# A change to a kernel

A Trainium2 kernel in Tile. Each change is traced through the code before it is run; then its result is given, and at the end why.

## The inputs

From the reference program:

~~~python
D_MODEL = 1024
BATCH = 1
SEQ = 512
DEPTH = 2
DEC_BATCH = 8
DEC_SEQ = 1
PAST_LEN = 2048
PAGE_SIZE = 128
N_A_LAYERS = DEPTH // 2
N_B_LAYERS = DEPTH - N_A_LAYERS
HEAD_DIM = 64
N_HEADS = D_MODEL // HEAD_DIM
N_KV_HEADS = 4
GROUP = N_HEADS // N_KV_HEADS
ROT_DIM = HEAD_DIM // 4
ROPE_THETA = 500000.0
WINDOW = 128
BLOCK = 128
CONV_WIDTH = 3
FFN_HIDDEN = -(-8 * D_MODEL // (3 * 256)) * 256
PLE_DIM = 256
RMS_EPS = 1e-6
NEG_INF = -1e30
kernel_name = "yoco_shortconv_swa_sink_decoder_step"
_drawn_inputs = setup_inputs
def setup_inputs(seed: int = 0) -> dict:
    key = jax.random.key(seed)
    ks = iter(jax.random.split(key, 40))
    f32 = jnp.float32
    def nrm(shape, scale):
        return jax.random.normal(next(ks), shape, f32) * scale
    w_buf = min(WINDOW, PAST_LEN)
    qw = N_HEADS * HEAD_DIM
    kvw = N_KV_HEADS * HEAD_DIM
    return {
        "x_prompt": nrm((BATCH, SEQ, D_MODEL), 1.0),
        "x_sample": nrm((DEC_BATCH, DEC_SEQ, D_MODEL), 1.0),
        "state_conv": nrm((N_A_LAYERS, DEC_BATCH, CONV_WIDTH - 1, D_MODEL), 1.0),
        "cache_k_win": nrm((DEC_BATCH, w_buf, N_KV_HEADS, HEAD_DIM), 1.0),
        "cache_v_win": nrm((DEC_BATCH, w_buf, N_KV_HEADS, HEAD_DIM), 1.0),
        "p_prompt": nrm((DEPTH, BATCH, SEQ, PLE_DIM), 1.0),
        "p_sample": nrm((DEPTH, DEC_BATCH, DEC_SEQ, PLE_DIM), 1.0),
        "norm_mix_g": 1.0 + nrm((DEPTH, D_MODEL), 0.02),
        "norm_ffn_g": 1.0 + nrm((DEPTH, D_MODEL), 0.02),
        "norm_ple_g": 1.0 + nrm((DEPTH, D_MODEL), 0.02),
        "kv_norm_g": 1.0 + nrm((D_MODEL,), 0.02),
        "final_norm_g": 1.0 + nrm((D_MODEL,), 0.02),
        "conv_w_in": nrm((N_A_LAYERS, D_MODEL, 3 * D_MODEL), D_MODEL ** -0.5),
        "conv_w": nrm((N_A_LAYERS, CONV_WIDTH, D_MODEL), CONV_WIDTH ** -0.5),
        "conv_w_out": nrm((N_A_LAYERS, D_MODEL, D_MODEL), D_MODEL ** -0.5),
        "w_k": nrm((D_MODEL, kvw), D_MODEL ** -0.5),
        "w_v": nrm((D_MODEL, kvw), D_MODEL ** -0.5),
        "w_q": nrm((N_B_LAYERS, D_MODEL, qw), D_MODEL ** -0.5),
        "sinks": nrm((N_B_LAYERS, N_HEADS), 0.5),
        "w_o": nrm((N_B_LAYERS, qw, D_MODEL), qw ** -0.5),
        "ffn_w_gate": nrm((DEPTH, D_MODEL, FFN_HIDDEN), D_MODEL ** -0.5),
        "ffn_w_up": nrm((DEPTH, D_MODEL, FFN_HIDDEN), D_MODEL ** -0.5),
        "ffn_w_down": nrm((DEPTH, FFN_HIDDEN, D_MODEL), FFN_HIDDEN ** -0.5),
        "ple_w_proj": nrm((DEPTH, PLE_DIM, D_MODEL), PLE_DIM ** -0.5),
        "ple_w_gate": nrm((DEPTH, D_MODEL, D_MODEL), D_MODEL ** -0.5),
    }
def setup_inputs(seed=0):
    import zlib
    import numpy as np
    out = dict(_drawn_inputs(seed))
    spreads = {}
    factors = {'norm_ffn_g': 3.933,
     'norm_ple_g': 64.0,
     'kv_norm_g': 8.374,
     'final_norm_g': 7.779,
     'sinks': 24.807}
    for name, (base, spread) in spreads.items():
        noise = np.random.default_rng([zlib.crc32(name.encode()), seed]).standard_normal(out[name].shape)
        drawn = base * np.exp(spread * noise) if base else spread * noise
        out[name] = __import__('jax').numpy.asarray(drawn.astype(out[name].dtype))
    for name, factor in factors.items():
        out[name] = (out[name] * factor).astype(out[name].dtype)
    return out
~~~

## The kernel

This version passes the check below. Lines that stand in the diff are not repeated here, as marked.

~~~python
from contextlib import ExitStack
import numpy as np
import concourse.bacc as bacc
import concourse.bass as bass
import concourse.tile as tile
from concourse import mybir
from concourse.bass_utils import run_bass_kernel_spmd
F32 = mybir.dt.float32
F32R = mybir.dt.float32r
I32 = mybir.dt.int32
AF = mybir.ActivationFunctionType
ALU = mybir.AluOpType
AX = mybir.AxisListType
D = 1024
S = 512
NB = 8
T = S + NB
TH = T // 2
KD = D // 128
FF = 2816
MF = FF // 128
PLE = 256
KP = PLE // 128
HD = 64
NH = 16
NKV = 4
GR = NH // NKV
WIN = 128
PAST = 2048
ROT = 16
THETA = 500000.0
EPS = 1e-6
NEG = -1e30
N_MIX0, N_FFN0, N_PLE0, N_KV, N_MIX1, N_FFN1, N_PLE1, N_FIN = range(8)
def _program(nc, a, o):
    with tile.TileContext(nc) as tc, ExitStack() as ctx:
        cp = ctx.enter_context(tc.tile_pool(name="const", bufs=1))
        ap = ctx.enter_context(tc.tile_pool(name="acts", bufs=1))
        tp = ctx.enter_context(tc.tile_pool(name="temps", bufs=6))
# ... lines 40 to 47 stand in the diff
            G.dma_start(t, a[name])
# ... lines 49 to 72 stand in the diff
            return g8[:, k:k + 1] if n == N_MIX1 else gains[:, n, k:k + 1]
        def slot(tag, shape, dt, name):
            return ap.tile(shape, dt, tag=tag, name=name)
# ... lines 76 to 82 stand in the diff
                tag = DTAGS[i]
                i += 1
                w = 1 if tag[0] == "E" else 2
                t = slot(tag, [128, w, 2, T], F32R, f"{name}{tag}")
                out += [(t[:, q, 0, :], t[:, q, 1, :]) for q in range(w)]
            return out[:n]
        def split_to(pair, src):
            A.copy(pair[0], src)
            V.tensor_tensor(pair[1], src, pair[0].bitcast(F32), ALU.subtract)
# ... lines 92 to 151 stand in the diff
        def after(m, norm, nids, pairs):
            norm.add(m)
            for nid, pr in zip(nids, pairs):
# ... lines 155 to 171 stand in the diff
            w = [convw[:, q, j:j + 1] for q in range(3)]
            c = temp(f"c{j}")
            A.mul(c, u, w[2])
            V.scalar_tensor_tensor(c[:, 1:S], u[:, 0:S - 1], w[1], c[:, 1:S], ALU.mult, ALU.add)
            V.scalar_tensor_tensor(c[:, 2:S], u[:, 0:S - 2], w[0], c[:, 2:S], ALU.mult, ALU.add)
            V.scalar_tensor_tensor(c[:, S:], cstate[:, j, 1, :], w[1], c[:, S:], ALU.mult, ALU.add)
            V.scalar_tensor_tensor(c[:, S:], cstate[:, j, 0, :], w[0], c[:, S:], ALU.mult, ALU.add)
            G.tensor_copy(cs[:, j, :2 + NB], u[:, S - 2:])
            V.tensor_tensor(c, c, r, ALU.mult)
            pb = dense(a["w_in"][3 * j + 2], cx, f"pb{j}")
# ... lines 182 to 293 stand in the diff
                V.tensor_tensor_reduce(P[:, j, :w], ps[:, j, :w], mask[:, 256 - w:], 1.0, -3e38,
                                       ALU.add, ALU.max, mxs[:, j:j + 1])
            sk = sinkb[:, 8 * p + 4 * e:8 * p + 4 * e + 4]
            V.tensor_tensor(mxs, mxs, sk, ALU.max)
            nmx = sp.tile([128, 4], F32, tag="nmx", name=f"nmx{nm_}")
            V.tensor_scalar(nmx, mxs, -1.0, None, ALU.mult)
            es = sp.tile([128, 4], F32, tag="es", name=f"es{nm_}")
            V.tensor_tensor(es, sk, mxs, ALU.subtract)
            A.activation(es, es, AF.Exp)
            sm = sp.tile([128, 4], F32, tag="sm", name=f"sm{nm_}")
# ... lines 304 to 342 stand in the diff
            G.tensor_copy(ks[:, p, :, WIN], ksm[:, p, :])
        vc = slot("DP", [128, NB, 256], F32, "vc")
        nc.sync.dma_start(vc, a["vc"])
# ... lines 346 to 353 stand in the diff
            for j in range(4):
                for e in range(2):
                    rows = slice(e * HD, (e + 1) * HD)
                    c0 = 8 * p + 4 * e + j
                    G.tensor_copy(qe[rows, c0:c0 + 7 * 144 + 1:144], qsm[rows, 4 * p + j, :])
            for b in range(NB):
                TE.matmul(psx[:, :WIN + 1], qe[:, b * 128:(b + 1) * 128], ks[:, p, b, :WIN + 1],
                          start=(p == 0 and b == 0), stop=(p == 1 and b == NB - 1))
        mxs = sp.tile([128, 1], F32, tag="smx", name="smx")
        V.tensor_reduce(mxs, psx[:, :WIN + 1], AX.X, ALU.max)
        V.tensor_tensor(mxs, mxs, sinkr, ALU.max)
        nmx = sp.tile([128, 1], F32, tag="snm", name="snm")
        V.tensor_scalar(nmx, mxs, -1.0, None, ALU.mult)
# ... lines 367 to 385 stand in the diff
                          pts[:, b * 16 + 8 * p:b * 16 + 8 * p + 8], start=True, stop=True)
            nw = pts[:, 128:256].rearrange("p (b c) -> p b c", b=NB)[:, :, 8 * p:8 * p + 8]
            V.tensor_tensor(sov[:, p], nw, vsm[:, p, :].unsqueeze(2).broadcast_to([128, NB, 8]), ALU.mult)
        V.tensor_tensor(sov, sov, pso, ALU.add)
        for p, (oh, ol) in enumerate((o0, o1)):
            for e in range(2):
                rows = slice(e * HD, (e + 1) * HD)
# ... lines 393 to 399 stand in the diff
        fx = [xpair(k, f"fx1{k}") for k in range(KD)]
        nf = Norm("f1")
# ... lines 402 to 413 stand in the diff
    "kw": (128, 2, WIN + NB),
    "vw": (128, 2, WIN + NB),
    "kc": (128, 2, NB, WIN),
    "vc": (WIN - 1, NB, 256),
}
def _wtiles(w):
    kin, kout = w.shape[-2:]
    w = w.reshape(w.shape[:-2] + (kin // 128, 128, kout // 128, 128))
    n = w.ndim - 4
    return w.transpose(tuple(range(n)) + (n + 2, n + 1, n, n + 3))
def _fmajor(x):
    t, f = x.shape
    return x.reshape(t, f // 128, 128).transpose(2, 1, 0)
def _tables():
    half = ROT // 2
    inv = np.power(np.float64(THETA), -np.arange(half, dtype=np.float64) / half).astype(np.float32)
    pos = np.concatenate([np.arange(S), np.full(NB, PAST)]).astype(np.float32)
    ang = (pos[:, None] * inv[None, :]).astype(np.float64)
    cos, sin = np.cos(ang).astype(np.float32).T, np.sin(ang).astype(np.float32).T
    c = np.ones((128, T), np.float32)
    s = np.zeros((128, T), np.float32)
    for b in (0, HD):
        c[b:b + half], c[b + half:b + ROT] = cos, cos
        s[b:b + half], s[b + half:b + ROT] = -sin, sin
    q = np.arange(WIN)[:, None]
    k = np.arange(2 * WIN)[None, :]
    ok = (q + WIN - k >= 0) & (q + WIN - k <= WIN)
    return c, s, np.where(ok, 0.0, NEG).astype(np.float32)
def _layout(i):
    i = {k: np.asarray(v) for k, v in i.items()}
    r = {}
    r["xT"] = _fmajor(np.concatenate([i["x_prompt"][0], i["x_sample"][:, 0]], 0))
    r["pT"] = np.stack([_fmajor(np.concatenate([i["p_prompt"][l, 0], i["p_sample"][l, :, 0]], 0)) for l in range(2)])
    w_in = i["conv_w_in"][0].reshape(D, 3, KD, 128)[:, [1, 2, 0]]
    r["w_in"] = _wtiles(w_in.transpose(0, 2, 1, 3).reshape(D, 3 * D))
    r["w_out"] = _wtiles(i["conv_w_out"][0])
    r["w_gate"] = _wtiles(i["ffn_w_gate"])
    r["w_up"] = _wtiles(i["ffn_w_up"])
    r["w_down"] = _wtiles(i["ffn_w_down"])
    r["w_pgate"] = _wtiles(i["ple_w_gate"])
    r["w_proj"] = _wtiles(i["ple_w_proj"])
    r["w_k"] = _wtiles(i["w_k"])
    r["w_v"] = _wtiles(i["w_v"])
    wq = i["w_q"][0].reshape(D, 2, 2, GR, HD).transpose(0, 1, 3, 2, 4).reshape(D, D)
    r["w_q"] = _wtiles(wq)
    wo = i["w_o"][0].reshape(2, 2, GR, HD, D).transpose(0, 2, 1, 3, 4).reshape(D, D)
    r["w_o"] = _wtiles(wo)
    g = np.stack([i["norm_mix_g"][0], i["norm_ffn_g"][0], i["norm_ple_g"][0], i["kv_norm_g"],
                  i["norm_mix_g"][1], i["norm_ffn_g"][1], i["norm_ple_g"][1], i["final_norm_g"]])
    r["gains"] = g.reshape(8, KD, 128).transpose(2, 0, 1)
    r["convw"] = i["conv_w"][0].reshape(3, KD, 128).transpose(2, 0, 1)
    r["cstate"] = i["state_conv"][0].reshape(NB, 2, KD, 128).transpose(3, 2, 1, 0)
    r["kc"] = i["cache_k_win"].reshape(NB, WIN, 2, 128).transpose(3, 2, 0, 1)
    r["vc"] = i["cache_v_win"].reshape(NB, WIN, 256).transpose(1, 0, 2)
    r["sinkb"] = np.broadcast_to(i["sinks"][0], (128, NH))
    r["sinkr"] = np.tile(i["sinks"][0], NB).reshape(128, 1)
    r["ident"] = np.eye(128, dtype=np.float32)
    r["tabc"], r["tabs"], r["mask"] = _tables()
    return {k: np.ascontiguousarray(v) for k, v in r.items()}
def kernel(**inputs):
    arrays = _layout(inputs)
    nc = bacc.Bacc("TRN2", target_bir_lowering=False, num_devices=1)
    a = {k: nc.dram_tensor(f"in_{k}", v.shape, mybir.dt.from_np(v.dtype), kind="ExternalInput").ap()
         for k, v in arrays.items()}
    o = {k: nc.dram_tensor(f"out_{k}", s, F32, kind="ExternalOutput").ap() for k, s in _OUTS.items()}
    _program(nc, a, o)
    res = run_bass_kernel_spmd(nc, [{f"in_{k}": v for k, v in arrays.items()}], core_ids=[0]).results[0]
    res = {k: np.asarray(res[f"out_{k}"]) for k in _OUTS}
    y = res["y"].transpose(2, 1, 0).reshape(T, D)
    cs = res["cs"].transpose(2, 1, 0).reshape(2 + 2 * NB, D)
    kw = res["kw"].transpose(2, 1, 0).reshape(WIN + NB, NKV, HD)
    vw = res["vw"].transpose(2, 1, 0).reshape(WIN + NB, NKV, HD)
    ksw = res["kc"].transpose(2, 3, 1, 0).reshape(NB, WIN, NKV, HD)
    vsw = np.concatenate([res["vc"].transpose(1, 0, 2).reshape(NB, WIN - 1, NKV, HD), vw[WIN:][:, None]], 1)
    c = np.ascontiguousarray
    return (c(y[:S][None]), c(y[S:][:, None]), c(cs[:2][None, None]),
            c(np.stack([cs[2 + NB:], cs[2:2 + NB]], 1)[None]),
            c(kw[:WIN][None]), c(vw[:WIN][None]), c(ksw), c(vsw))
~~~

## The check

Each version is built for the chip and then run in the instruction-level simulator with its race detector on. The run must end, and the outputs must be finite and agree with the reference within bounds. A version can fail by a data race, a semaphore race, a deadlock, NaN or inf, wrong values, a read of memory that it has not written, or a refusal by the build. The simulator fills memory that was never written with NaN and refuses most reads of bytes that still belong to an earlier tile. Tile gives a tile its slot at its first write; tiles of one tag take their slots in the order in which the code first writes them, while other ready work may be reordered; a deadlock over slots is found when the kernel is built. The race detector takes semaphore waits and drains, with what follows from them, as order. Queue order serves between TensorE's matmuls and transposes, except in the row-tile case below; on another engine it does not order a compute instruction's write after an earlier compute instruction's read, whatever the distance. It also counts as data races, when nothing orders them, two engines on one PSUM bank and 32-partition quadrant, reads included; two matmuls from different row tiles of one tiling mode into one bank and quadrant; and two Pool instructions in which different Q7 cores both read or both write the same 16 partitions, the cores being counted from each operand's start partition. A wait on an engine's compute instruction covers its earlier compute instructions. Most reads of SBUF or PSUM bytes last written under another tensor's name are refused, padding included.

## Change 1, to the kernel above

~~~diff
--- before.py
+++ after.py
@@ -40,8 +40,8 @@
         sp = ctx.enter_context(tc.tile_pool(name="small", bufs=4))
         wr = ctx.enter_context(tc.tile_pool(name="wraw", bufs=3))
         wp = ctx.enter_context(tc.tile_pool(name="wpair", bufs=4))
-        pp = ctx.enter_context(tc.tile_pool(name="ps2", bufs=3, space=bass.MemoryType.PSUM))
-        pq = ctx.enter_context(tc.tile_pool(name="ps1", bufs=2, space=bass.MemoryType.PSUM))
+        pp = ctx.enter_context(tc.tile_pool(name="ps2", bufs=1, space=bass.MemoryType.PSUM))
+        pq = ctx.enter_context(tc.tile_pool(name="ps1", bufs=1, space=bass.MemoryType.PSUM))
         V, A, G, TE = nc.vector, nc.scalar, nc.gpsimd, nc.tensor
         def const(name, shape):
             t = cp.tile(shape, F32, tag=name, name=name)
@@ -49,24 +49,20 @@
             return t
         def temp(name, dt=F32, shape=None):
             return tp.tile(shape or [128, T], dt, tag="t", name=name)
+        banks = {"tags": "ABC", "i": 0}
         def ps2(name):
-            return pp.tile([128, 2, 512], F32, tag="ps2", name=name)
+            tags = banks["tags"]
+            banks["i"] += 1
+            return pp.tile([128, 2, 512], F32, tag=tags[banks["i"] % len(tags)], name=name)
+        def ps1(name, shape=None):
+            return pq.tile(shape or [128, 512], F32, tag="b", bufs=1, name=name)
         def halves(t):
             return t.rearrange("p (a c) -> p a c", a=2)
+        gains = const("gains", [128, 8, KD])
         h = [cp.tile([128, T], F32, tag=f"h{k}", name=f"h{k}") for k in range(KD)]
-        for k in range(KD):
-            (nc.sync if k % 2 == 0 else A).dma_start(h[k], a["xT"][:, k, :])
-        gains = const("gains", [128, 8, KD])
-        ones = cp.tile([128, 128], F32, tag="ones", name="ones")
+        nc.sync.dma_start(h[0], a["xT"][:, 0, :])
+        ones = cp.tile([128, 1], F32, tag="ones", name="ones")
         G.memset(ones, 1.0 / D)
-        convw = const("convw", [128, 3, KD])
-        cstate = const("cstate", [128, KD, 2, NB])
-        ident = const("ident", [128, 128])
-        tabc = const("tabc", [128, T])
-        tabs = const("tabs", [128, T])
-        mask = const("mask", [128, 2 * WIN])
-        sinkb = const("sinkb", [128, NH])
-        sinkr = const("sinkr", [128, 1])
         g8 = cp.tile([128, KD], F32, tag="g8", name="g8")
         V.tensor_scalar(g8, gains[:, N_MIX1, :], HD ** -0.5, None, ALU.mult)
         def gain(n, k):
@@ -76,7 +72,7 @@
         def xpair(i, name):
             t = slot(f"X{i}", [128, 2, T], F32R, name)
             return t[:, 0, :], t[:, 1, :]
-        DTAGS = ["D0", "D1", "E0", "E1"] + [f"D{i}" for i in range(3, 11)]
+        DTAGS = ["E2", "E3", "E4", "E5", "E0", "E1"] + [f"D{i}" for i in range(3, 11)]
         def dpairs(n, first, name):
             out, i = [], first
             while len(out) < n:
@@ -92,60 +88,89 @@
         def prep(pair, n, k):
             A.mul(pair[0], h[k], gain(n, k))
             V.scalar_tensor_tensor(pair[1], h[k], gain(n, k), pair[0].bitcast(F32), ALU.mult, ALU.subtract)
-        def wsplit(w, name):
+        def wsplit(w, name, step=8, dst=None):
             kt = w.shape[1]
             res = []
-            for k0 in range(0, kt, 8):
-                n = min(8, kt - k0)
+            for k0 in range(0, kt, step):
+                n = min(step, kt - k0)
                 raw = wr.tile([128, 8, 128], F32, tag="raw", name=f"{name}r{k0}")
                 nc.sync.dma_start(raw[:, :n], w[:, k0:k0 + n, :])
                 for q0 in range(0, n, 4):
                     q = min(4, n - q0)
-                    pr = wp.tile([128, 2, 4, 128], F32R, tag="pair", name=f"{name}p{k0 + q0}")
+                    if dst is None:
+                        pr = wp.tile([128, 2, 4, 128], F32R, tag="pair", name=f"{name}p{k0 + q0}")
+                    else:
+                        pr = dst[:, :, k0 + q0:k0 + q0 + q]
                     A.copy(pr[:, 0, :q], raw[:, q0:q0 + q])
                     V.tensor_tensor(pr[:, 1, :q], raw[:, q0:q0 + q], pr[:, 0, :q].bitcast(F32), ALU.subtract)
                     res += [(pr[:, 0, i, :], pr[:, 1, i, :]) for i in range(q)]
             return res
-        def dense(w, xs, name):
+        def dense(w, xs, name, mid=None, ws=None):
             ps = ps2(name)
-            ws = wsplit(w, name)
+            ws = ws or wsplit(w, name)
             n = len(ws)
             for k in range(n):
+                if mid and k == 5:
+                    mid()
                 (wh, wl), (xh, xl) = ws[k], xs[k]
                 for i, (l, r) in enumerate(((wh, xh), (wh, xl), (wl, xh))):
                     for c in range(2):
                         TE.matmul(ps[:, c, :TH], l, r[:, c * TH:(c + 1) * TH],
                                   start=(k == 0 and i == 0), stop=(k == n - 1 and i == 2))
             return ps[:, :, :TH]
+        def products(ps, ws, xs, cols, mid=None):
+            n = len(ws)
+            for k in range(n):
+                if mid and k == 5:
+                    mid()
+                (wh, wl), (xh, xl) = ws[k], xs[k]
+                for i, (l, r) in enumerate(((wh, xh), (wh, xl), (wl, xh))):
+                    TE.matmul(ps, l, r[:, cols], start=(k == 0 and i == 0), stop=(k == n - 1 and i == 2))
         class Norm:
-            def __init__(self, name):
-                self.name = name
+            def __init__(self, name, cols=slice(0, T), tag="r"):
+                self.name, self.cols, self.tag, self.n = name, cols, tag, 0
+                self.w = cols.stop - cols.start
                 self.acc = cp.tile([128, T], F32, tag="acc", name=f"acc{name}")
-                self.n = 0
             def add(self, k):
+                x, acc = h[k][:, self.cols], self.acc[:, :self.w]
                 if self.n == 0:
-                    A.activation(self.acc, h[k], AF.Square)
+                    A.activation(acc, x, AF.Square)
                 else:
-                    sq = temp(f"sq{self.name}{k}")
-                    A.activation(sq, h[k], AF.Square)
-                    V.tensor_tensor(self.acc, self.acc, sq, ALU.add)
+                    sq = temp(f"sq{self.name}{k}")[:, :self.w]
+                    A.activation(sq, x, AF.Square)
+                    V.tensor_tensor(acc, acc, sq, ALU.add)
                 self.n += 1
             def finish(self):
-                ms = ps2(f"ms{self.name}")
-                for c in range(2):
-                    TE.matmul(ms[:, c, :TH], ones, self.acc[:, c * TH:(c + 1) * TH], start=True, stop=True)
-                x = temp(f"x{self.name}")
-                V.tensor_scalar(halves(x), ms[:, :, :TH], EPS, None, ALU.add)
-                yi = temp(f"yi{self.name}", I32)
+                nm_, w = self.name, self.w
+                q = 104 if w == T else 52
+                nq = w // q
+                ms = ps1(f"ms{nm_}", [128, 16])
+                for c in range(nq):
+                    TE.matmul(ms[:q, c:c + 1], self.acc[:, c * q:(c + 1) * q], ones, start=True, stop=True)
+                x, yi, y, e = (sp.tile([128, 8], d, tag=f"n{i}", bufs=1, name=f"n{i}{nm_}")[:q, :nq]
+                               for i, d in enumerate((F32, I32, F32, F32)))
+                V.tensor_scalar(x, ms[:q, :nq], EPS, None, ALU.add)
                 V.tensor_scalar(yi, x.bitcast(I32), 1, None, ALU.logical_shift_right)
-                y = cp.tile([128, T], F32, tag="r", bufs=2, name=f"r{self.name}")
                 V.tensor_scalar(y.bitcast(I32), yi, -1.0, 1597463007.0, ALU.mult, ALU.add)
-                e = temp(f"e{self.name}")
                 for _ in range(3):
                     V.scalar_tensor_tensor(e, y, -0.5, y, ALU.mult, ALU.mult)
                     V.tensor_tensor(e, e, x, ALU.mult)
                     V.scalar_tensor_tensor(y, e, 1.5, y, ALU.add, ALU.mult)
-                return y
+                yr = sp.tile([128, 2, 8], F32R, tag="nr", bufs=1, name=f"nr{nm_}")
+                V.tensor_copy(yr[:q, 0, :nq], y)
+                V.tensor_tensor(yr[:q, 1, :nq], y, yr[:q, 0, :nq].bitcast(F32), ALU.subtract)
+                r = self.r = cp.tile([128, T], F32, tag=self.tag, name=f"r{nm_}")
+                n0 = min(nq, 4)
+                for lo, hi, tag in ((0, n0, "o"), (n0, nq, "b")):
+                    if lo == hi:
+                        continue
+                    ps = pq.tile([128, 512], F32, tag=tag, name=f"rb{nm_}{lo}")
+                    for c in range(lo, hi):
+                        for i in range(2):
+                            TE.matmul(ps[:, (c - lo) * q:(c - lo + 1) * q],
+                                      yr[:q, i, c:c + 1].broadcast_to([q, 128]), identr[:q, :q],
+                                      start=(i == 0), stop=(i == 1))
+                    A.copy(r[:, lo * q:hi * q], ps[:, :(hi - lo) * q])
         def resid(m, ps, norm, nid, pair):
             V.tensor_tensor(halves(h[m]), halves(h[m]), ps, ALU.add)
             after(m, norm, nid, pair)
@@ -155,17 +180,34 @@
                 prep(pr[m], nid, m)
         cx = [xpair(k, f"cx{k}") for k in range(KD)]
         nm = Norm("c")
+        prep(cx[0], N_MIX0, 0)
+        w00 = wsplit(a["w_in"][0], "w00", 4)
+        for k in range(1, KD):
+            nc.sync.dma_start(h[k], a["xT"][:, k, :])
+        for k in range(1, KD):
+            prep(cx[k], N_MIX0, k)
+        ident = const("ident", [128, 128])
+        identr = cp.tile([128, 128], F32R, tag="identr", name="identr")
+        A.copy(identr, ident)
+        convw = const("convw", [128, 3, KD])
+        cstate = const("cstate", [128, KD, 2, NB])
+        tabc = const("tabc", [128, T])
+        tabs = const("tabs", [128, T])
+        mask = const("mask", [128, 2 * WIN])
+        sinkb = const("sinkb", [128, NH])
+        sinkr = const("sinkr", [128, 1])
         for k in range(KD):
-            after(k, nm, (N_MIX0,), (cx,))
-        r = nm.finish()
-        r2 = temp("r2")
-        V.tensor_tensor(r2, r, r, ALU.mult)
+            nm.add(k)
         cs = cp.tile([128, KD, 2 + 2 * NB], F32, tag="cs", name="cs")
         G.tensor_copy(cs[:, :, 2 + NB:], cstate[:, :, 1, :])
         yx = dpairs(KD, 0, "y")
         for j in range(KD):
-            pc = dense(a["w_in"][3 * j], cx, f"pc{j}")
-            px_ = dense(a["w_in"][3 * j + 1], cx, f"px{j}")
+            pc = dense(a["w_in"][3 * j], cx, f"pc{j}", ws=w00 if j == 0 else None)
+            px_ = dense(a["w_in"][3 * j + 1], cx, f"px{j}", nm.finish if j == 0 else None)
+            if j == 0:
+                r = nm.r
+                r2 = cp.tile([128, T], F32, tag="r2", name="r2")
+                V.tensor_tensor(r2, r, r, ALU.mult)
             u = temp(f"u{j}")
             V.tensor_tensor(halves(u), px_, halves(r2), ALU.mult)
             V.tensor_tensor(halves(u), pc, halves(u), ALU.mult)
@@ -182,112 +224,116 @@
             V.tensor_tensor(halves(c), pb, halves(c), ALU.mult)
             split_to(yx[j], c)
         nc.sync.dma_start(o["cs"], cs)
-        def ffn_ple(i, fx, nf, nids_next, pairs_next, norm_next):
-            r = nf.finish()
+        def ffn(i, fx, nf):
             dp = slot("DP", [128, KP, 2, T], F32R, f"p{i}")
             pe = [(dp[:, q, 0, :], dp[:, q, 1, :]) for q in range(KP)]
+            hid = dpairs(MF, 0, f"hid{i}")
+            for m in range(MF):
+                pg = dense(a["w_gate"][i, m], fx, f"g{i}{m}", nf.finish if m == 0 else None)
+                t = temp(f"tg{i}{m}")
+                V.tensor_tensor(halves(t), pg, halves(nf.r), ALU.mult)
+                A.activation(t, t, AF.Silu)
+                pu = dense(a["w_up"][i, m], fx, f"u{i}{m}")
+                u = temp(f"tu{i}{m}")
+                V.tensor_tensor(halves(u), pu, halves(nf.r), ALU.mult)
+                V.tensor_tensor(u, t, u, ALU.mult)
+                split_to(hid[m], u)
             for q in range(KP):
                 pt = temp(f"pt{i}{q}")
                 nc.sync.dma_start(pt, a["pT"][i, :, q, :])
                 split_to(pe[q], pt)
-            hid = dpairs(MF, 0, f"hid{i}")
-            for m in range(MF):
-                pg = dense(a["w_gate"][i, m], fx, f"g{i}{m}")
-                t = temp(f"tg{i}{m}")
-                V.tensor_tensor(halves(t), pg, halves(r), ALU.mult)
-                A.activation(t, t, AF.Silu)
-                pu = dense(a["w_up"][i, m], fx, f"u{i}{m}")
-                u = temp(f"tu{i}{m}")
-                V.tensor_tensor(halves(u), pu, halves(r), ALU.mult)
-                V.tensor_tensor(u, t, u, ALU.mult)
-                split_to(hid[m], u)
             px = [xpair(k, f"px{i}{k}") for k in range(KD)]
             nq = Norm(f"q{i}")
             for m in range(KD):
                 pd = dense(a["w_down"][i, m], hid, f"d{i}{m}")
                 resid(m, pd, nq, ((N_PLE0, N_PLE1)[i],), (px,))
-            r = nq.finish()
-            pairs = pairs_next()
-            nn = Norm(norm_next)
-            for m in range(KD):
-                pg = dense(a["w_pgate"][i, m], px, f"pg{i}{m}")
-                t = temp(f"tq{i}{m}")
-                V.tensor_tensor(halves(t), pg, halves(r), ALU.mult)
-                A.activation(t, t, AF.Sigmoid)
-                pj = dense(a["w_proj"][i, m], pe, f"pj{i}{m}")
-                V.tensor_tensor(halves(t), pj, halves(t), ALU.mult)
-                V.tensor_tensor(h[m], h[m], t, ALU.add)
-                after(m, nn, nids_next, pairs)
-            return pairs, nn
+            return px, pe, nq
         fx = [xpair(k, f"fx0{k}") for k in range(KD)]
         nf = Norm("f0")
         for m in range(KD):
             po = dense(a["w_out"][m], yx, f"po{m}")
             resid(m, po, nf, (N_FFN0,), (fx,))
-        (kx, mx), nk = ffn_ple(0, fx, nf, (N_KV, N_MIX1),
-                               lambda: (dpairs(KD, 0, "kx"), dpairs(KD, 5, "mx")), "k")
-        r = nk.finish()
+        px, pe, nq = ffn(0, fx, nf)
+        kx, mx = dpairs(KD, 0, "kx"), dpairs(KD, 7, "mx")
+        nk = Norm("k")
+        for m in range(KD):
+            pg = dense(a["w_pgate"][0, m], px, f"pg0{m}", nq.finish if m == 0 else None)
+            t = temp(f"tq0{m}")
+            V.tensor_tensor(halves(t), pg, halves(nq.r), ALU.mult)
+            A.activation(t, t, AF.Sigmoid)
+            pj = dense(a["w_proj"][0, m], pe, f"pj0{m}")
+            V.tensor_tensor(halves(t), pj, halves(t), ALU.mult)
+            V.tensor_tensor(h[m], h[m], t, ALU.add)
+            after(m, nk, (N_KV, N_MIX1), (kx, mx))
         dp = slot("DP", [128, 2, T], F32, "rope")
         cr, sr = dp[:, 0, :], dp[:, 1, :]
-        V.tensor_tensor(cr, tabc, r, ALU.mult)
-        V.tensor_tensor(sr, tabs, r, ALU.mult)
         shuf = list(range(8, 16)) + list(range(0, 8)) + list(range(16, 32))
         ksm = cp.tile([128, 2, NB], F32, tag="ksm", name="ksm")
         vsm = cp.tile([128, 2, NB], F32, tag="vsm", name="vsm")
         qsm = cp.tile([128, 8, NB], F32, tag="qsm", name="qsm")
-        def rope(ps, name):
+        def rope(ps, name, t=None):
             q = temp(f"{name}a")
             V.stream_shuffle(halves(q), ps, shuf)
             V.tensor_tensor(q, q, sr, ALU.mult)
-            t = temp(f"{name}b")
+            t = temp(f"{name}b") if t is None else t
             V.tensor_tensor(halves(t), ps, halves(cr), ALU.mult)
             V.tensor_tensor(t, t, q, ALU.add)
             return t
-        kk = dpairs(2, 9, "kk")
+        def dup(dst, src, e):
+            nc.sync.dma_start(dst[(1 - e) * HD:(2 - e) * HD].bitcast(F32), src[e * HD:(e + 1) * HD].bitcast(F32))
+        def ksplit(p, tag, t):
+            kt = slot(tag, [128, 2, 2, T], F32R, f"kk{p}")
+            for e in range(2):
+                rows = slice(e * HD, (e + 1) * HD)
+                A.copy(kt[rows, e, 0], t[rows])
+                V.tensor_tensor(kt[rows, e, 1], t[rows], kt[rows, e, 0].bitcast(F32), ALU.subtract)
+                dup(kt[:, e], kt[:, e], e)
+            return kt
+        kt32 = []
         for p in range(2):
-            t = rope(dense(a["w_k"][p], kx, f"k{p}"), f"k{p}")
+            pk = dense(a["w_k"][p], kx, f"k{p}", nk.finish if p == 0 else None)
+            if p == 0:
+                r = nk.r
+                V.tensor_tensor(cr, tabc, r, ALU.mult)
+                V.tensor_tensor(sr, tabs, r, ALU.mult)
+            t = rope(pk, f"k{p}", cp.tile([128, T], F32, tag="k32", name="k32") if p else None)
             nc.sync.dma_start(o["kw"][:, p, :], t[:, S - WIN:])
             G.tensor_copy(ksm[:, p, :], t[:, S:])
-            split_to(kk[p], t)
-        vt = []
+            kt32.append(t)
+        vv = slot("D9", [128, 2, 2, 4, 128], F32R, "vv")
         for p in range(2):
             pv = dense(a["w_v"][p], kx, f"v{p}")
-            t = cp.tile([128, T], F32, tag="vt", bufs=2, name=f"vt{p}")
+            t = temp(f"vt{p}")
             V.tensor_tensor(halves(t), pv, halves(r), ALU.mult)
             nc.sync.dma_start(o["vw"][:, p, :], t[:, S - WIN:])
             G.tensor_copy(vsm[:, p, :], t[:, S:])
-            vt.append(t)
-        def vpad(p, tag):
-            t = slot(tag, [128, 2, 4, 2, 128], F32R, f"vp{p}")
-            G.memset(t[:, :, :, 0, HD:].bitcast(F32), 0.0)
-            G.memset(t[:, :, :, 1, :HD].bitcast(F32), 0.0)
-            ps = pq.tile([128, 4, 128], F32, tag="ps1", name=f"vps{p}")
+            ps = ps1(f"vps{p}", [128, 4, 128])
             for n in range(4):
-                TE.transpose(ps[:, n, :], vt[p][:, n * 128:(n + 1) * 128], ident)
-            for e in range(2):
-                c = slice(e * HD, (e + 1) * HD)
-                A.copy(t[:, 0, :, e, c], ps[:, :, c])
-                V.tensor_tensor(t[:, 1, :, e, c], ps[:, :, c], t[:, 0, :, e, c].bitcast(F32), ALU.subtract)
-            return t
+                TE.transpose(ps[:, n, :], t[:, n * 128:(n + 1) * 128], ident)
+            A.copy(vv[:, p, 0], ps)
+            V.tensor_tensor(vv[:, p, 1], ps, vv[:, p, 0].bitcast(F32), ALU.subtract)
+        kk0 = ksplit(0, "D8", kt32[0])
         qx = [None] * 8
         def qtile(t_):
-            qx[t_] = xpair(t_, f"q{t_}")
+            qx[t_] = q2 = slot(f"X{t_}", [128, 2, T], F32R, f"q{t_}")
             t = rope(dense(a["w_q"][t_], mx, f"q{t_}"), f"q{t_}")
             G.tensor_copy(qsm[:, t_, :], t[:, S:])
-            split_to(qx[t_], t)
-        def unit(p, n, e, vp, pv):
-            rows = slice(e * HD, (e + 1) * HD)
+            lo = temp(f"qlo{t_}", F32R)
+            for e in range(2):
+                rows = slice(e * HD, (e + 1) * HD)
+                A.copy(q2[rows, e], t[rows])
+                V.tensor_tensor(lo[rows], t[rows], q2[rows, e].bitcast(F32), ALU.subtract)
+                dup(q2[:, e], lo, e)
+        def unit(p, n, e, kt, po, rc):
             nk_ = 1 if n == 0 else 2
             kc = slice(max(n - 1, 0) * 128, (n + 1) * 128)
             w = nk_ * 128
             nm_ = f"{p}{n}{e}"
-            ps = pp.tile([128, 4, 256], F32, tag="ps2", name=f"s{nm_}")
+            ps = pp.tile([128, 4, 256], F32, tag="C", name=f"s{nm_}")
             for j in range(4):
-                qh, ql = qx[4 * p + j]
-                kh, kl = kk[p]
-                for i, (l, r_) in enumerate(((qh, kh), (qh, kl), (ql, kh))):
-                    TE.matmul(ps[:, j, :w], l[rows, n * 128:(n + 1) * 128], r_[rows, kc],
-                              start=(i == 0), stop=(i == 2))
+                for i in range(2):
+                    TE.matmul(ps[:, j, :w], qx[4 * p + j][:, e, n * 128:(n + 1) * 128], kt[:, e, i, kc],
+                              start=(i == 0), stop=(i == 1))
             P = slot(f"E{e}", [128, 4, 256], F32, f"P{nm_}")
             mxs = sp.tile([128, 4], F32, tag="mxs", name=f"mxs{nm_}")
             for j in range(4):
@@ -304,39 +350,46 @@
             for j in range(4):
                 A.activation(P[:, j, :w], P[:, j, :w], AF.Exp, bias=nmx[:, j:j + 1], accum_out=sm[:, j:j + 1])
             V.tensor_tensor(sm, sm, es, ALU.add)
-            V.reciprocal(sm, sm)
+            V.reciprocal(rc[:, :, e], sm)
+            PT = [slot(f"E{2 + 2 * e + i}", [128, 2, 512], F32R, f"PT{nm_}{i}") for i in range(2)]
+            for c in range(nk_):
+                pt = ps1(f"pt{nm_}{c}")
+                for j in range(4):
+                    TE.transpose(pt[:, j * 128:(j + 1) * 128], P[:, j, c * 128:(c + 1) * 128], ident)
+                A.copy(PT[0][:, c], pt)
+                V.tensor_tensor(PT[1][:, c], pt, PT[0][:, c].bitcast(F32), ALU.subtract)
             for j in range(4):
-                V.tensor_scalar(P[:, j, :w], P[:, j, :w], sm[:, j:j + 1], None, ALU.mult)
-            pt = ps2(f"pt{nm_}")
-            for c in range(nk_):
+                for c in range(nk_):
+                    b = n - nk_ + 1 + c
+                    for i, (x, y) in enumerate(((0, 0), (0, 1), (1, 0))):
+                        TE.matmul(po[:, j, e], PT[x][:, c, j * 128:(j + 1) * 128],
+                                  vv[:, p, y, b, e * HD:(e + 1) * HD],
+                                  start=(c == 0 and i == 0), stop=(c == nk_ - 1 and i == 2))
+        def attn(p, kt, oh, ol):
+            for n in range(4):
+                po = pq.tile([128, 4, 2, HD], F32, tag="o", bufs=1, name=f"po{p}{n}")
+                rc = sp.tile([128, 4, 2], F32, tag="rc", name=f"rc{p}{n}")
+                for e in range(2):
+                    unit(p, n, e, kt, po, rc)
+                on = cp.tile([128, 4, 2, HD], F32, tag="on", name=f"on{p}{n}")
+                V.tensor_tensor(on.rearrange("p j e d -> p (j e) d"), po.rearrange("p j e d -> p (j e) d"),
+                                rc.rearrange("p j e -> p (j e)").unsqueeze(2).broadcast_to([128, 8, HD]), ALU.mult)
+                ot = ps1(f"ot{p}{n}", [128, 4, 128])
                 for j in range(4):
-                    TE.transpose(pt[:, c, j * 128:(j + 1) * 128], P[:, j, c * 128:(c + 1) * 128], ident)
-            PT = slot(f"D{e}", [128, 2, 2, 512], F32R, f"PT{nm_}")
-            A.copy(PT[:, 0, :nk_], pt[:, :nk_])
-            V.tensor_tensor(PT[:, 1, :nk_], pt[:, :nk_], PT[:, 0, :nk_].bitcast(F32), ALU.subtract)
-            for c in range(nk_):
-                b = n - nk_ + 1 + c
-                for i, (x, y) in enumerate(((0, 0), (0, 1), (1, 0))):
-                    TE.matmul(pv, vp[:, x, b, e, :], PT[:, y, c, :],
-                              start=(e == 0 and c == 0 and i == 0), stop=(e == 1 and c == nk_ - 1 and i == 2))
-        def attn(p, vp, oh, ol):
-            for n in range(4):
-                pv = pq.tile([128, 512], F32, tag="ps1", name=f"pv{p}{n}")
-                for e in range(2):
-                    unit(p, n, e, vp, pv)
-                pv4 = pv.rearrange("p (j c) -> p j c", j=4)
+                    TE.transpose(ot[:, j], on[:, j].rearrange("p e d -> p (e d)"), ident)
                 c = slice(n * 128, (n + 1) * 128)
-                A.copy(oh[:, :, c], pv4)
-                V.tensor_tensor(ol[:, :, c], pv4, oh[:, :, c].bitcast(F32), ALU.subtract)
+                A.copy(oh[:, :, c], ot)
+                V.tensor_tensor(ol[:, :, c], ot, oh[:, :, c].bitcast(F32), ALU.subtract)
         def otiles(p, th, tl):
             return slot(th, [128, 4, T], F32R, f"oh{p}"), slot(tl, [128, 4, T], F32R, f"ol{p}")
         for t_ in range(4):
             qtile(t_)
-        vp0 = vpad(0, "D9")
+        banks["tags"] = "AB"
         o0 = otiles(0, "D3", "D10")
-        attn(0, vp0, *o0)
+        attn(0, kk0, *o0)
         for t_ in range(4, 8):
             qtile(t_)
+        kk1 = ksplit(1, "D4", kt32[1])
         ks = slot("D7", [128, 2, NB, WIN + 2], F32, "ks")
         for p in range(2):
             nc.sync.dma_start(ks[:, p, :, :WIN], a["kc"][:, p, :, :])
@@ -346,8 +399,7 @@
         nc.sync.dma_start(o["kc"], ks[:, :, :, 1:WIN + 1])
         nc.sync.dma_start(o["vc"], vc[1:])
         o1 = otiles(1, "D5", "D6")
-        vp1 = vpad(1, "D4")
-        psx = pq.tile([128, 512], F32, tag="ps1", name="psx")
+        psx = ps1("psx")
         for p in range(2):
             qe = slot(f"X{p}", [128, NB * 128], F32, f"qe{p}")
             G.memset(qe, 0.0)
@@ -367,19 +419,18 @@
         es = sp.tile([128, 1], F32, tag="ses", name="ses")
         A.activation(es, sinkr, AF.Exp, bias=nmx)
         sm = sp.tile([128, 1], F32, tag="ssm", name="ssm")
-        P = temp("sP")
+        P = slot("X2", [128, T], F32, "sP")
         A.activation(P[:, :WIN + 1], psx[:, :WIN + 1], AF.Exp, bias=nmx, accum_out=sm)
         V.tensor_tensor(sm, sm, es, ALU.add)
         V.reciprocal(sm, sm)
         V.tensor_scalar(P[:, :WIN + 1], P[:, :WIN + 1], sm, None, ALU.mult)
-        pst = pq.tile([128, 512], F32, tag="ps1", name="pst")
+        pst = ps1("pst")
         TE.transpose(pst[:, :128], P[:, :128], ident)
         TE.matmul(pst[:, 128:256], P[:, WIN:WIN + 1].broadcast_to([128, 128]), ident, start=True, stop=True)
-        pts = temp("sPT")
+        pts = slot("X3", [128, 2, T], F32, "sPT")[:, 0, :]
         V.tensor_copy(pts[:, :256], pst[:, :256])
-        pso = pq.tile([128, 2, NB, 8], F32, tag="ps1", name="pso")
-        so = temp("so")
-        sov = so[:, :2 * NB * 8].rearrange("p (g b c) -> p g b c", g=2, b=NB)
+        pso = ps1("pso", [128, 2, NB, 8])
+        sov = cp.tile([128, 2, NB, 8], F32, tag="so", name="so")
         for p in range(2):
             for b in range(NB):
                 TE.matmul(pso[:, p, b, :], vc[:, b, p * 128:(p + 1) * 128],
@@ -393,7 +444,7 @@
                 src = sov[rows, p, :, 4 * e:4 * e + 4].rearrange("p b j -> p j b")
                 A.copy(oh[rows, :, S:], src)
                 V.tensor_tensor(ol[rows, :, S:], src, oh[rows, :, S:].bitcast(F32), ALU.subtract)
-        attn(1, vp1, *o1)
+        attn(1, kk1, *o1)
         for m in range(KD):
             po = dense(a["w_o"][m, :, 0:4], [(o0[0][:, j], o0[1][:, j]) for j in range(4)], f"o0{m}")
             V.tensor_tensor(halves(h[m]), halves(h[m]), po, ALU.add)
@@ -402,12 +453,37 @@
         for m in range(KD):
             po = dense(a["w_o"][m, :, 4:8], [(o1[0][:, j], o1[1][:, j]) for j in range(4)], f"o1{m}")
             resid(m, po, nf, (N_FFN1,), (fx,))
-        _, ny = ffn_ple(1, fx, nf, (), lambda: (), "y")
-        r = ny.finish()
-        for k in range(KD):
-            t = temp(f"y{k}")
-            V.scalar_tensor_tensor(t, h[k], gain(N_FIN, k), r, ALU.mult, ALU.mult)
-            nc.sync.dma_start(o["y"][:, k, :], t)
+        banks["tags"] = "ABC"
+        px, pe, nq = ffn(1, fx, nf)
+        wg = []
+        for m in range(KD):
+            t = slot(f"D{3 + m}", [128, 2, KD, 128], F32R, f"wg{m}")
+            wg.append([(t[:, 0, k], t[:, 1, k]) for k in range(KD)])
+            wsplit(a["w_pgate"][1, m], f"wg{m}", dst=t)
+        wj = []
+        for m in range(0, KD, 2):
+            t = slot(f"E{m // 2}", [128, 2, 2, KP, 128], F32R, f"wj{m}")
+            for q in range(2):
+                wsplit(a["w_proj"][1, m + q], f"wj{m + q}", dst=t[:, q])
+                wj.append([(t[:, q, 0, k], t[:, q, 1, k]) for k in range(KP)])
+        for cols in (slice(0, 312), slice(312, T)):
+            w = cols.stop - cols.start
+            ny = Norm(f"y{w}", cols, "k32")
+            for m in range(KD):
+                ps = ps2(f"pg1{m}{w}")
+                products(ps[:, 0, :w], wg[m], px, cols, nq.finish if m == 0 and cols.start == 0 else None)
+                t = temp(f"tq1{m}{w}")[:, :w]
+                V.tensor_tensor(t, ps[:, 0, :w], nq.r[:, cols], ALU.mult)
+                A.activation(t, t, AF.Sigmoid)
+                products(ps[:, 1, :w], wj[m], pe, cols)
+                V.tensor_tensor(t, ps[:, 1, :w], t, ALU.mult)
+                V.tensor_tensor(h[m][:, cols], h[m][:, cols], t, ALU.add)
+                ny.add(m)
+            ny.finish()
+            for k in range(KD):
+                t = temp(f"y{k}{w}")[:, :w]
+                V.scalar_tensor_tensor(t, h[k][:, cols], gain(N_FIN, k), ny.r[:, :w], ALU.mult, ALU.mult)
+                nc.sync.dma_start(o["y"][:, k, cols], t)
 _OUTS = {
     "y": (128, KD, T),
     "cs": (128, KD, 2 + 2 * NB),
~~~

### Trace

1. Hunks in diff order.
- Pools: `ps2` has bufs=1 with tags A, B, C; `ps1` has tags "b" and "o".
- Constants: `ones` shrinks to [128,1], most constants load later, `identr` is new.
- DTAGS: D0 and D1 become E2 to E5.
- `wsplit` gains `step` and `dst`; `dense` gains `mid` and `ws`; `products` is new.
- Norm: column sums on TensorE, Newton steps on [104,5] or [52,6]/[52,4], broadcast through `identr`.
- ffn: split out of `ffn_ple`; `pe` is loaded later.
- K/V/Q: `ksplit`, `vv`, `dup` DMAs, K=128 score products.
- unit/attn: probabilities stay unnormalised, output has queries on partitions, then a transpose.
- Sample step: tiles in X2 and X3, PSUM "b".
- Tail: weights pre-split into D3–D10 and E0–E3, columns handled as 312 + 208.

2. PSUM. Each [128,2,512] F32 tile takes two banks, so A, B, C take 6; "b" and "o" take one each. Total 8 of 8. The unit's [128,4,256] is 4096 B, which is C's size. While `banks["tags"] = "AB"`, projections stay off C. It fits.

3. SBUF, bytes per partition padded to 32. const: h 16640, gains 256, ones 32, convw 96, cstate 512, ident and identr 1024, tabc and tabs 4160, mask 1024, sinkb/sinkr/g8 128, acc/r/r2/k32 8320, cs 576, ksm/vsm/qsm 384, on 2048, so 512: 35712. acts: X 33280, DP 8320, E0–E5 24960, D3–D10 66560: 133120. temps 12480, wraw 12288, wpair 16384. small: eight four-buffer tags 1024, rc 128, n0–n3 128, nr 64: 1344. Sum 211328 against 208 KiB = 212992, which the Trainium skill gives as about usable. It leaves about 1,500 B; the earlier version came to 210496.

4. DTAGS. `dpairs(MF, 0)` gives six E pairs plus eight D tags of two pairs: exactly 22. `kx` takes E2–E5, E0, E1, D3, which is 8. `mx` from index 7 takes D4–D7, which is 8. D8 (kk0), D9 (vv) and D10 (ol0) do not meet these. D3 becomes oh0 after the last w_v read; D4 becomes kk1 after `qtile(7)`; D5, D6 and D7 likewise. P in E0/E1 and PT in E2–E5 follow `kx`. Each new tile is first written after its predecessor's last read in the code.

5. Norm over T: q=104, nq=5, 5·104=520. `TE.matmul(ms[:q, c:c + 1], self.acc[...], ones...)` contracts 128 partitions and gives means on 104 rows. Each column is a finished group, so the next start clears only bits that no open group needs. `yr[:q, i, c:c+1].broadcast_to([q,128])` times `identr[:q,:q]` gives out[m,t] = yr[t], hi plus lo. Columns 0–3 go to "o" (416 wide), column 4 to "b". For 312: q=52, nq=6, splits 4 and 2. For 208: nq=4, and `if lo == hi` skips the empty part. All `r` columns used are written.

6. Can K=52 give two row tiles in one bank? `yr[:52]` and `identr[:52]` always start at partition 0, so there is a single row position. M=52 in `ms` also starts at partition 0. That closes.

7. Can `mid` break an open accumulation? `dense` pauses at k=5 with its group in A/B/C, while finish writes "b" and "o". Different banks mean the start flag leaves that group's bits alone; the Trainium skill says the zero region is the single bank of the output. Every dense with `mid` has 8 k-tiles, so finish does run. `nm.r`, `nf.r`, `nq.r` and `nk.r` are all read after that dense returns.

8. Single-buffer acc and r. nk's acc is first written in `after(0, nk, ...)`, past `nq.finish` in pg00. `nf.r` has its last read at m=21, before nq's r. In the tail, ny's r takes tag "k32", so `nq.r` survives into the 208 pass; kt32[1] was last read in `ksplit(1)`. The second ny r waits for the first y reads, which wait for nothing later. No cycle.

9. Weights. `w00` holds two pairs out of four and px0 takes the other two; pc0's matmuls need nothing of px0. `wsplit(dst=t)` slices `dst[:, :, k0+q0:...]`, 8192 B inside the 8320 B D slots; wj is 4096 B inside E's 4160 B. These wait for hid's last w_down matmul, and their raw tiles come after w_down's raws in order.

10. K and Q. `kt[:, e]` holds hi and lo of head e in its own 64 rows, and `dup` copies both into the other rows. `q2[:, e]` has hi in rows e and lo in the other rows. The contraction over 128 rows gives qh·kh+ql·kh, then qh·kl+ql·kl: the full product. `dup` bitcasts both sides to F32, so no DMA cast is asked of the sync queue. `lo` is written in both row halves before each copy. All starts are at 0 or 64, equal for both vector inputs. The bytes are already rounded by the F32R writes. Whether the build accepts a DMA-written F32R operand is unresolved; the Trainium skill does not say.

11. Temps, six slots: kt32[0] is held across k1a, vt0 and vt1 until `ksplit(0)`; each qtile takes a, b and lo. Held slots stay below six.

12. unit, n=0: nk_=1, w=128, b=0. n=2: kc=128..383, b=1, 2. Output `po[:, j, e]` has closed groups: for each j all c and i run in order within bank "o". PT[x]·vv[y] skips only lo·lo. `rc[:, :, e]` is written for e=0 and 1 before `on`. rc's (j e) order matches po. The transpose of `on[:, j]` gives rows e·64+d, which is w_o's (p, j, e, d) order. The scale 1/sm applied after the sum equals the former scaling of P.

13. Sample step: psx, pst, pso share "b" in sequence. P needs psx, pst needs P, and pts empties pst before pso. X0–X3 were last read in attn(0). `pts` reads only columns below 256, all written by `V.tensor_copy`. `sov` is fully written before the add. That closes.

14. Tail: `ps[:, 0, :w]` and `ps[:, 1, :w]` are separate banks of one tile. px and pe were prepared for all 520 columns. Each pass updates its own h columns, acc uses `:w`, and y is stored for `cols`; 312+208=520 covers the output.

15. Forecast: no access or value fault was found. Remaining doubts are build rules for the F32R operands (the DMA copies, the zero-step stationary) and the margin of about 1,500 B. The riskiest new access is the score product's read of rows filled by `dup`; `dup(q2[:, e], lo, e)` and `dup(kt[:, e], kt[:, e], e)` write every one of those rows first, as F32R-rounded bytes. A pass is expected.

Verdict before the run: it passes the check (chance of passing: 77 in 100).

### Result

The version passed the check.

## Why change 1 passed

A near version deadlocked:

~~~text
DeadlockException: Deadlock detected!
Tile ry312_14185 (needed by I-14195, InstTensorCopy from kernel.py::173) is waiting for a slot of tag 'r' of pool 'const' (bufs=1); all of that tag's slots are held by rq1_13850.
Tile pg13208_14342 (needed by I-14343, InstMatmult from kernel.py::128) is waiting for a slot of tag 'A' of pool 'ps2' (bufs=1); all of that tag's slots are held by pg10208_14227.
Tile pg14208_14381 (needed by I-14382, InstMatmult from kernel.py::128) is waiting for a slot of tag 'B' of pool 'ps2' (bufs=1); all of that tag's slots are held by pg11208_14264.
[cut]
~~~

From that version to this one:

~~~diff
--- before.py
+++ after.py
@@ -128,6 +128,6 @@
                     TE.matmul(ps, l, r[:, cols], start=(k == 0 and i == 0), stop=(k == n - 1 and i == 2))
         class Norm:
-            def __init__(self, name, cols=slice(0, T)):
-                self.name, self.cols, self.n = name, cols, 0
+            def __init__(self, name, cols=slice(0, T), tag="r"):
+                self.name, self.cols, self.tag, self.n = name, cols, tag, 0
                 self.w = cols.stop - cols.start
                 self.acc = cp.tile([128, T], F32, tag="acc", name=f"acc{name}")
@@ -160,5 +160,5 @@
                 V.tensor_copy(yr[:q, 0, :nq], y)
                 V.tensor_tensor(yr[:q, 1, :nq], y, yr[:q, 0, :nq].bitcast(F32), ALU.subtract)
-                r = self.r = cp.tile([128, T], F32, tag="r", name=f"r{nm_}")
+                r = self.r = cp.tile([128, T], F32, tag=self.tag, name=f"r{nm_}")
                 n0 = min(nq, 4)
                 for lo, hi, tag in ((0, n0, "o"), (n0, nq, "b")):
@@ -469,5 +469,5 @@
         for cols in (slice(0, 312), slice(312, T)):
             w = cols.stop - cols.start
-            ny = Norm(f"y{w}", cols)
+            ny = Norm(f"y{w}", cols, "k32")
             for m in range(KD):
                 ps = ps2(f"pg1{m}{w}")
~~~

The easiest place to break was the tail, where two column passes share one `nq.r`. The 208 pass still reads it in `V.tensor_tensor(t, ps[:, 0, :w], nq.r[:, cols], ALU.mult)`, while `ny.finish()` of the 312 pass must already write a new factor. `ny = Norm(f"y{w}", cols, "k32")` with `tag=self.tag` gives that factor another slot. Its previous holder, `kt32[1]`, is last read in `ksplit(1, "D4", kt32[1])`, long before.

The near version had `tag="r"`. Its message names `ry312` waiting for tag 'r', held by `rq1`, and pg tiles of the 208 pass stuck on A and B. The likely closing link, cut from the message, is the six-slot tag "t". The `y{k}312` temporaries are first written before `tq10208` in code order and need `ry312`; `tq10208` must be written before pg10208 and `rq1` are released.

The rules are the stated one that a tag's tiles are first written in code order, and, from the message, that `rq1` holds the only slot. The second `ny` factor waits only for the first's reads in the y loop, so "k32" with one slot makes no new cycle. The deadlock was found at build, so that version gives no program.

On a chip. No chip run of this version is shown, and a pass in the simulator leaves that open.

The trace in hindsight. Step 8 decided it: it names tag "k32", the survival of `nq.r` into the 208 pass, and the last read of kt32[1]. It did not trace the temporaries through which the near version's cycle likely closes; step 11 stops before the tail.

One step is false. Step 10 says "`lo` is written in both row halves before each copy". The loop writes `lo[rows]` and calls `dup(q2[:, e], lo, e)` within the same trip, so before the e=0 copy only rows 0 to 63 are written. Those are the rows that this copy reads, so the conclusion stands.

The space sum recounts to 211328, and 210496 before. The pass settles, for this checker, the open doubts over DMA-written F32R operands, the zero-step stationary operand and the margin of about 1,500 B.

To carry over. When a loop is split into column passes, check each single-slot tile read in every pass against what an earlier pass's tail first writes under that tag, including temporaries whose order ties the passes together.
